# A change to a kernel

A Trainium2 kernel in raw Bass. Each change is traced through the code before it is run; then its result is given, and at the end why.

## The inputs

From the reference program:

~~~python
D_MODEL = 2048
BATCH = 1
SEQ = 256
DEPTH = 4
CHUNK = 64
Q_BLOCK = 128
N_MIXERS = 3
N_A = (DEPTH + 2) // 3
N_B = (DEPTH + 1) // 3
N_C = DEPTH // 3
PLE_DIM = 256
ROPE_THETA = 10000.0
EPS = 1e-6
DA_HEAD_DIM = 128
DA_V_DIM = 2 * DA_HEAD_DIM
DA_HEADS = D_MODEL // DA_V_DIM
DA_WIDTH = DA_HEADS * DA_V_DIM
MLA_NOPE = 128
MLA_ROPE = 64
MLA_V = 128
MLA_HEADS = D_MODEL // MLA_V
MLA_Q_RANK = 512
MLA_KV_RANK = 512
MLA_WIDTH = MLA_HEADS * MLA_V
LRU_WIDTH = D_MODEL
LRU_BLOCKS = 8
LRU_BLOCK = LRU_WIDTH // LRU_BLOCKS
CONV_WIDTH = 4
LRU_C = 8.0
F32 = jnp.float32
DEPTH_2 = 2
N_A_LAYERS = DEPTH_2 // 2
N_B_LAYERS = DEPTH_2 - N_A_LAYERS
SSD_EXPAND = 2
SSD_D_INNER = SSD_EXPAND * D_MODEL
SSD_HEAD_DIM = 64
SSD_N_HEADS = SSD_D_INNER // SSD_HEAD_DIM
SSD_N_GROUPS = 8
SSD_HEADS_PER_GROUP = SSD_N_HEADS // SSD_N_GROUPS
SSD_D_STATE = 128
SSD_CONV_W = 4
SSD_CHUNK = 256
SSD_BC_DIM = SSD_N_GROUPS * SSD_D_STATE
SSD_CONV_DIM = SSD_D_INNER + 2 * SSD_BC_DIM
def setup_inputs(seed=0):
    out = dict(first_inputs(seed))
    for name, value in second_inputs(seed + 1).items():
        if name != "x":
            out[name + "_2"] = value
    return out
def setup_inputs(seed=0):
    import zlib
    import numpy as np
    out = dict(_drawn_inputs(seed))
    spreads = {}
    factors = {'a_lambda_k1': 5.25,
     'a_lambda_q2': 3.025,
     'b_cq_norm': 8.0,
     'b_ckv_norm': 8.0,
     'b_q_nope_norm': 8.0,
     'b_q_rope_norm': 8.0,
     'b_k_nope_norm': 8.0,
     'b_k_rope_norm': 8.0,
     'c_b_a': 41.33,
     'c_b_x': 8.0,
     'ple_norm': 3.669,
     'ada_b_2': 8.0,
     'ln_g_2': 3.936,
     'ln_b_2': 4.018,
     'a_conv_b_2': 8.0,
     'a_D_2': 64.0,
     'a_norm_g_2': 26.151}
    for name, (base, spread) in spreads.items():
        noise = np.random.default_rng([zlib.crc32(name.encode()), seed]).standard_normal(out[name].shape)
        drawn = base * np.exp(spread * noise) if base else spread * noise
        out[name] = __import__('jax').numpy.asarray(drawn.astype(out[name].dtype))
    for name, factor in factors.items():
        out[name] = (out[name] * factor).astype(out[name].dtype)
    return out
~~~

## The kernel

This version passes the check below. Parts that the changes do not touch are left out, as marked.

~~~python
from contextlib import ExitStack, contextmanager
import math
import numpy as np
import concourse.bass as bass
from concourse import mybir
F32 = mybir.dt.float32
F32R = mybir.dt.float32r
I32 = mybir.dt.int32
ALU = mybir.AluOpType
ACT = mybir.ActivationFunctionType
AX = mybir.AxisListType
MUL, ADD, SUB, MAX, MIN = ALU.mult, ALU.add, ALU.subtract, ALU.max, ALU.min
P = 128
SEQ = 256
D = 2048
DT = D // P
DEPTH = 4
SLOT = 16
HALF = SLOT // 2 * P
RAW, SPLIT = 4, 2
A_HEADS = 8
B_PAIRS = 8
# ... lines 23 to 41 left out
NVEC = _at
# ... lines 43 to 46 left out
_at = 0
for _name, _n in CONST_PARTS:
# ... lines 49 to 54 stand in the diff
    def __init__(self, counts, who):
        self.k, self.i, self.per, self.bank = {}, None, {}, 0
        self.counts, self.who = counts, who
    def at(self, name, more=0):
        k = self.k.get(name, 0) + more
        n = self.per.get(name, 0)
        if self.i is None or n == 0:
            return max(k, 0)
        return self.i * n + k
    def next(self, name, n=1):
        self.k[name] = self.k.get(name, 0) + n
        return self.at(name)
# ... lines 67 to 71 left out
    def loop(self, eng, name, first, last):
        per = self.counts.get((self.who, name), {})
        start = dict(self.k)
        with eng.Fori(first, last) as i:
            self.i, self.per = i, per
            for n, v in per.items():
                self.k[n] = self.k.get(n, 0) - first * v
            inside = dict(self.k)
            yield i
            seen = {n: v - inside.get(n, 0) for n, v in self.k.items() if v != inside.get(n, 0)}
        self.i, self.per = None, {}
        assert seen == per, (self.who, name, seen)
        self.k = {n: start.get(n, 0) + (last - first) * seen.get(n, 0) for n in set(start) | set(seen)}
# ... lines 85 to 91 stand in the diff
    def sem(name):
        return ctx.enter_context(nc.semaphore(name))
    h = sb("h", [P, DT, SEQ])
    raw = [sb(f"w_raw{n}", [P, SLOT * P]) for n in range(RAW)]
    w_hi = [sb(f"w_hi{n}", [P, SLOT * P], F32R) for n in range(SPLIT)]
    w_lo = [sb(f"w_lo{n}", [P, SLOT * P], F32R) for n in range(SPLIT)]
    p_hi, p_lo = sb("p_hi", [P, DT, SEQ], F32R), sb("p_lo", [P, DT, SEQ], F32R)
    q_hi, q_lo = sb("q_hi", [P, DT, SEQ], F32R), sb("q_lo", [P, DT, SEQ], F32R)
    c_hi, c_lo = sb("c_hi", [P, 8, SEQ], F32R), sb("c_lo", [P, 8, SEQ], F32R)
    vec = sb("vec", [P, NVEC])
# ... lines 102 to 104 left out
    rstd = sb("rstd", [P, SEQ])
    acc = sb("acc", [P, SEQ])
    sq = sb("sq", [P, 2, SEQ])
    rsn = sb("rsn", [P, 3, SEQ])
# ... lines 109 to 115 left out
    def view(at, *shape):
        n = int(np.prod(shape))
        assert at + n <= scratch.shape[1], (at + n, scratch.shape)
        v = scratch[:, at:at + n]
        if len(shape) == 2:
            v = v.rearrange("p (a b) -> p a b", a=shape[0])
        if len(shape) == 3:
            v = v.rearrange("p (a b c) -> p a b c", a=shape[0], b=shape[1])
        return v
    G = [ctx.enter_context(nc.psum_tensor(f"g{n}", [P, 512], F32)) for n in range(2)]
    bN = ctx.enter_context(nc.psum_tensor("norm_bank", [P, 512], F32))
    bR = ctx.enter_context(nc.psum_tensor("rope_bank", [P, 512], F32))
    bT = ctx.enter_context(nc.psum_tensor("turn_bank", [P, 512], F32))
    bS = [ctx.enter_context(nc.psum_tensor(f"score_bank{n}", [P, 512], F32)) for n in range(2)]
    bO = ctx.enter_context(nc.psum_tensor("out_bank", [P, 512], F32))
    small_in = sem("small_in")
    h_in = sem("h_in")
    p_in = sem("p_in")
    landed = [sem(f"landed{n}") for n in range(RAW)]
    hi_ready, lo_ready = sem("hi_ready"), sem("lo_ready")
    half_used = sem("half_used")
    tile_done, tile_taken = sem("tile_done"), sem("tile_taken")
    x_hi, x_lo = sem("x_hi"), sem("x_lo")
    res_ready = sem("res_ready")
    squared, summed = sem("squared"), sem("summed")
    norm_summed, factor_ready = sem("norm_summed"), sem("factor_ready")
    rot_done, rot_read = sem("rot_done"), sem("rot_read")
    scaled, cos_done, roped = sem("scaled"), sem("cos_done"), sem("roped")
    turn_done, turn_read = sem("turn_done"), sem("turn_read")
    scored, score_read, maxed, exped = sem("scored"), sem("score_read"), sem("maxed"), sem("exped")
    weighted, mixed, mixed_read, y_ready = sem("weighted"), sem("mixed"), sem("mixed_read"), sem("y_ready")
# ... lines 147 to 153 stand in the diff
    soft_in, soft_out = sem("soft_in"), sem("soft_out")
    gates_in, gates_out, chain_in, chain_out = sem("gates_in"), sem("gates_out"), sem("chain_in"), sem("chain_out")
    gated, conv_done = sem("gated"), sem("conv_done")
    ada_in, ada_z, ada_out, mod_ready = sem("ada_in"), sem("ada_z"), sem("ada_out"), sem("mod_ready")
    swap_in, dt_ready, conved = sem("swap_in"), sem("dt_ready"), sem("conved")
    masked, rows_done, rows_read, decayed = sem("masked"), sem("rows_done"), sem("rows_read"), sem("decayed")
    m_ready, yd_done, s_y_ready, s_sq = sem("m_ready"), sem("yd_done"), sem("s_y_ready"), sem("s_sq")
    s_sum, cb_done, cb_read, gluon = sem("s_sum"), sem("cb_done"), sem("cb_read"), sem("gluon")
# ... lines 162 to 166 left out
    def K(name, n=None, rows=P):
        a = CON[name]
        w = dict(CONST_PARTS)[name] if n is None else n
        return con[0:rows, a:a + w]
# ... lines 171 to 173 left out
    at = 0
# ... lines 175 to 181 left out
    gz = view(at, 2, SEQ); at += 2 * SEQ
    zc = view(at, 2, SEQ); at += 2 * SEQ
# ... lines 184 to 193 stand in the diff
    bsk = view(7 * SEQ, 2, SEQ)
    b_pe = view(9 * SEQ, SEQ)
# ... lines 196 to 214 left out
    s_y = view(8 * SEQ, 4, SEQ)
# ... lines 216 to 234 left out
        c = Steps(counts, "sp")
# ... lines 236 to 252 left out
    def _(pe):
        c = Steps(counts, "pe")
        def slot():
            c.next("slot")
            pe.wait_ge(lo_ready, c.at("slot") * 2 + -1)
            return (c.k["slot"] - 1) % SPLIT
        def second_half():
            pe.wait_ge(lo_ready, c.at("slot") * 2)
        def tile(w, blocks, hi, lo, ks, fresh=False, arriving=0):
# ... lines 262 to 277 left out
        def norm(mats, srcs, need, value):
            pe.wait_ge(factor_ready, c.at("norm"))
            pe.wait_ge(need, value)
            for n, s in enumerate(srcs):
                last = pe.matmul(bN[:, 0:SEQ], mats, s, start=n == 0, stop=n == len(srcs) - 1)
            last.then_inc(norm_summed, 1)
            c.next("norm")
# ... lines 285 to 305 left out
        def square_tiles(hi, lo, arriving=0):
            w = slot()
            tile(w, range(SLOT), hi, lo, range(SLOT), arriving=arriving)
        def mod_slot(m, fresh=False):
# ... lines 310 to 324 left out
        def mod_columns():
            pe.wait_ge(tile_taken, c.at("tile"))
            g = G[c.bank]
            c.bank ^= 1
            for e in range(2):
# ... lines 330 to 351 stand in the diff
                    square_tiles(*y)
            gates(*x)
        def a_turn_weights():
            turn([sm[:, 0, 0:P], sm[:, 0, P:2 * P], sm[:, 0, 2 * P:3 * P]], weighted, c.next("weighted"))
        def a_mix():
            pe.wait_ge(turn_read, c.at("turn"))
            pe.wait_ge(y_ready, c.at("mixed"))
# ... lines 359 to 362 left out
                                 start=False, stop=True)
# ... lines 364 to 370 stand in the diff
                if first and j == 0:
# ... lines 372 to 396 left out
        def layer_a(x, y):
            hi, lo = x
# ... lines 399 to 409 stand in the diff
            c.bank = 0
            mod_slot(0, fresh=True)
# ... lines 412 to 460 left out
        def layer_b(x, y):
            hi, lo = x
            for n in range(9):
# ... lines 464 to 466 left out
                if n in (4, 8):
                    c.next("sq_head", 4)
                    norm(K("avg_512"), [b_csq[:, n - 4 + m] for m in range(4)], sq_head, c.k["sq_head"])
            norm(K("avg_64"), [bsq[:, 0]], sq_head, c.next("sq_head"))
            rotate(b_cs[:, 0], K("swap_64"))
# ... lines 472 to 486 stand in the diff
                if n == 0:
                    model_norm()
            with c.loop(pe, "c_in", 1, 3):
                for _ in range(4):
                    square_tiles(*x)
            for g in range(5):
                if g < 4:
                    w = slot()
                    pe.wait_ge(x_lo, c.next("x", 5 if g == 3 else 1))
                    for n in range(8):
                        k = 4 * (g % 2) + 2 * (n // 4)
# ... lines 498 to 505 stand in the diff
            pe.wait_ge(masked, c.next("rows"))
            pe.wait_ge(rows_read, c.at("rows", -1))
            ones = K("ones")
            pe.matmul(bR[:, 0:SEQ], ones[0:64], s_acm[0], start=True, stop=True)
            pe.matmul(bS[1][:, 0:SEQ], ones[64:P], s_acm[1], start=True, stop=True).then_inc(rows_done, 1)
# ... lines 511 to 598 left out
        def d_head(prev, first=False):
# ... lines 600 to 635 left out
        for layer in range(DEPTH):
# ... lines 637 to 646 left out
    def _(act):
        c = Steps(counts, "act")
        def link(ins):
            ins.then_inc(act_step, 1)
            act.wait_ge(act_step, c.next("act"))
# ... lines 652 to 654 left out
        def hi_ahead(half, ahead=2):
            k = c.k["slot"] + ahead - 1
            cols = slice(half * HALF, (half + 1) * HALF)
            if half == 0:
                act.wait_ge(landed[k % RAW], c.fours("slot", ahead - 1) * 16)
            act.activation(w_hi[k % SPLIT][:, cols], raw[k % RAW][:, cols], ACT.Copy).then_inc(hi_ready, 1)
# ... lines 661 to 665 left out
        def tick(tiles=1, read=False):
            c.next("slot")
            if tiles == 1:
                act.wait_ge(half_used, c.next("half"))
            else:
                act.wait_ge(tile_done, c.at("tile", (tiles + 1) // 2))
            hi_ahead(0)
            act.wait_ge(tile_done, c.next("tile", tiles))
            hi_ahead(1)
            if read:
                act.wait_ge(tile_taken, c.at("tile"))
        def tail(n, hi, gain, sem_, value, par):
            hold(sem_, value)
            act.activation(hi[:, n], h[:, n], ACT.Copy, scale=gain).then_inc(x_hi, 1)
            hold(summed, c.at("sum", -1))
            act.activation(sq[:, par], h[:, n], ACT.Square).then_inc(squared, 1)
            c.next("sum")
        def factor(dst, eps="eps_6"):
            act.wait_ge(factor_ready, c.at("norm"))
# ... lines 685 to 702 stand in the diff
                            act.wait_ge(res_ready, c.next("res"))
                        else:
                            tail(i * 4 + (8 * half + j), hi, vec[:, bass.ds(i * 4 + (gain_at + 8 * half + j), 1)],
                                 res_ready, c.next("res"), j % 2)
                    for j in range(4):
                        tick()
                        sigmoid(zg[:, j % 2], clamped, c.next("clamped"))
                        if j:
                            finish(j - 1)
# ... lines 712 to 717 stand in the diff
                    tail(i * 4 + j, x[0], vec[:, bass.ds(i * 4 + (a + j), 1)], tile_taken, c.at("tile"), j % 2)
            factor(rstd[:])
            gates(y[0], VEC["norm_gain"] + (layer + 1) * DT, layer == DEPTH - 1)
        def turned(dst, src):
            act.wait_ge(turn_done, c.next("turn"))
# ... lines 723 to 737 left out
        def a_head(y, i, prev, first):
            for j in range(8):
# ... lines 740 to 744 left out
                if j in (1, 2, 3, 4):
                    factor(rsn[:, (j - 1) % 2])
                if j == 1 and prev:
                    turned(pt, bT[:, 0:384])
# ... lines 749 to 755 stand in the diff
                    turned(vtok[:, :, (j - 5) * P:(j - 4) * P], bT[:, 0:SEQ].rearrange("p (a b) -> p a b", a=2))
                if j in (6, 7):
                    sigmoid(zc[:, j - 6], clamped, c.next("clamped"))
                if j == 7:
                    a_softmax()
                if j % 2 == 0:
                    tick()
                if j in (3, 7):
                    c.next("tile")
# ... lines 765 to 777 stand in the diff
            act.activation(dst, src, ACT.Square).then_inc(sq_head, 1)
        def b_y_hi(y, i):
            hold(y_ready, c.next("y"))
            act.activation(y[0][:, bass.ds(i * 2, 2), :], b_yo.rearrange("p (a b) -> p a b", a=2), ACT.Copy).then_inc(x_hi, 1)
# ... lines 782 to 788 stand in the diff
                squares(bsq[:, n], bq[:, n])
            tick()
# ... lines 791 to 802 left out
            sigmoid(b_zc[:, 0], clamped, c.next("clamped"))
            if prev:
                b_y_hi(y, i - 1)
# ... lines 806 to 811 stand in the diff
                               accum_out=tiny[:, 8 + 2 * s:9 + 2 * s])
                last = act.activation(b_sm[:, s, P:384], b_sm[:, s, P:384], ACT.Exp, bias=tiny[:, 5 + 2 * s:6 + 2 * s],
                                      accum_out=tiny[:, 9 + 2 * s:10 + 2 * s])
            last.then_inc(exped, 1)
            c.next("tile")
        def layer_b(layer, x, y):
            for n in range(9):
# ... lines 819 to 826 left out
                else:
                    squares(bsq[:, 0], b_cs[:, 0])
                if n == 4:
                    factor(b_rq)
# ... lines 831 to 841 stand in the diff
        def softplus(e, u, w, l):
            act.wait_ge(soft_in, c.next("soft"))
            act.activation(e, u, ACT.Exp, scale=-1.0).then_inc(soft_out, 1)
# ... lines 845 to 866 left out
        def layer_c(layer, x, y):
# ... lines 868 to 876 left out
            for g in range(5):
# ... lines 878 to 884 left out
                for j in range(4):
# ... lines 886 to 892 left out
                    if g < 4 and j == 0:
# ... lines 894 to 903 stand in the diff
            act.activation(c_hi[:, 0:2], p_raw, ACT.Copy).then_inc(p_hi_ready, 1)
        def modulated(hi, at, norm=False):
            for i in range(4):
                for j in range(4):
# ... lines 908 to 910 left out
                    act.activation(hi[:, n], h[:, n], ACT.Identity, bias=mod[:, bass.ds(i * 4 + (at + j), 1)],
                                   scale=mod[:, bass.ds(i * 4 + (at + DT + j), 1)]).then_inc(x_hi, 1)
# ... lines 913 to 1019 left out
        for n, (sin, half) in enumerate(((sin_a, cos_a), (sin_b, cos_b))):
# ... lines 1021 to 1026 left out
        link(act.activation(b, b, ACT.Exp, scale=-1.0))
        link(act.activation(b, b, ACT.Ln, bias=1.0))
        act.activation(b, b, ACT.Exp, scale=-1.0).then_inc(ada_z, 1)
# ... lines 1030 to 1046 left out
        for layer in range(DEPTH):
# ... lines 1048 to 1057 left out
    def _(dve):
        c = Steps(counts, "dve")
        def link(ins):
            ins.then_inc(dve_step, 1)
            dve.wait_ge(dve_step, c.next("dve"))
        def lo_half(half, ahead=2):
            k = c.k["slot"] + ahead - 1
            cols = slice(half * HALF, (half + 1) * HALF)
            dve.wait_ge(hi_ready, c.at("slot", ahead) * 2 + (half - 1) if half == 0 else c.at("slot", ahead) * 2)
            dve.tensor_tensor(w_lo[k % SPLIT][:, cols], raw[k % RAW][:, cols], w_hi[k % SPLIT][:, cols], SUB).then_inc(lo_ready, 1)
        def begin():
            c.next("slot")
            lo_half(0)
        def take():
            dve.wait_ge(tile_done, c.next("tile"))
            g = G[c.bank][:, 0:SEQ]
            c.bank ^= 1
            return g
# ... lines 1076 to 1084 left out
        def mod_columns(i, at):
            two = lambda base: bass.ds(i * 4 + (base + at), 2)
            dve.tensor_tensor(mod[:, two(0)], take()[:, 0:2], vec[:, two(VEC["ada_b"])], ADD).then_inc(tile_taken, 1)
        def tail(n, x, gain):
            dve.wait_ge(x_hi, c.next("x"))
            dve.scalar_tensor_tensor(x[1][:, n], h[:, n], gain, x[0][:, n], MUL, SUB).then_inc(x_lo, 1)
        def factor():
# ... lines 1092 to 1128 stand in the diff
                for j in range(4):
                    n = i * 4 + j
                    begin()
                    g = take()
                    dve.tensor_tensor(h[:, n], g, h[:, n], ADD).then_inc(tile_taken, 1)
# ... lines 1134 to 1153 left out
        def a_finish(j):
            factor()
            for e in range(2):
                last = dve.tensor_tensor(gz[:, e], gz[:, e], rsn[:, 2], MUL)
            link(last)
            for e in range(2):
                last = dve.scalar_tensor_tensor(yo[:, e * SEQ:(e + 1) * SEQ], bO[:, e * SEQ:(e + 1) * SEQ],
                                                tiny[:, 16 + 2 * j + e:17 + 2 * j + e], gz[:, e], MUL, MUL)
            last.then_inc(y_ready, 1)
            dve.wait_ge(y_ready, c.next("y"))
# ... lines 1164 to 1167 left out
        def a_head(y, i, prev, first, jl):
            for j in range(8):
# ... lines 1170 to 1203 left out
                if j == 7:
# ... lines 1205 to 1212 left out
                    last.then_inc(maxed, 1)
                if j % 2 == 0:
                    mod_tick(j // 2)
                if j in (3, 7):
                    mod_columns(i, 64 * jl + j // 2 - 1)
# ... lines 1218 to 1230 stand in the diff
        def b_scale(buf, gain, fac):
            dve.scalar_tensor_tensor(buf, buf, gain, fac, MUL, MUL).then_inc(scaled, 1)
            c.next("scaled")
        def rope(dst, sin, other):
            dve.wait_ge(rot_done, c.next("rot"))
# ... lines 1236 to 1239 left out
        def b_finish():
# ... lines 1241 to 1244 left out
            dve.wait_ge(mixed, c.next("mixed"))
            dve.tensor_tensor(b_yo, bO[:], b_gz.rearrange("p a b -> p (a b)"), MUL).then_inc(y_ready, 1)
            dve.wait_ge(y_ready, c.next("y"))
        def b_y_lo(y, i):
# ... lines 1249 to 1255 stand in the diff
            for n in range(3):
                g = take()
                dve.wait_ge(weighted, c.at("exped"))
# ... lines 1259 to 1292 left out
            begin()
            g = take()
# ... lines 1295 to 1300 stand in the diff
            dve.wait_ge(score_read, c.at("scored"))
            for s in range(2):
                dve.tensor_reduce(tiny[:, 4 + 2 * s:5 + 2 * s], b_sm[:, s, 0:P], AX.X, MAX, negate=True)
                last = dve.tensor_reduce(tiny[:, 5 + 2 * s:6 + 2 * s], b_sm[:, s, P:384], AX.X, MAX, negate=True)
            last.then_inc(maxed, 1)
# ... lines 1306 to 1313 left out
        def layer_b(layer, x, y):
            for n in range(9):
# ... lines 1316 to 1321 left out
                if n < 8:
                    name = "b_cq_norm" if n < 4 else "b_ckv_norm"
                    dve.wait_ge(x_hi, c.next("x"))
                    dve.scalar_tensor_tensor(c_lo[:, n], b_cs[:, n % 2], V(name, n % 4), c_hi[:, n], MUL, SUB).then_inc(x_lo, 1)
                    dve.wait_ge(x_lo, c.at("x"))
            c.next("norm", 2)
            factor()
            b_scale(b_cs[:, 0], V("b_kr"), rsn[:, 0])
# ... lines 1330 to 1340 stand in the diff
            out_and_gates(layer, x, y)
        def softplus(z, e, u, w, l, out):
            dve.scalar_tensor_tensor(u, z, -1.0, z, MUL, MAX).then_inc(soft_in, 1)
            dve.wait_ge(soft_out, c.next("soft"))
            dve.tensor_scalar(u, e, 1.0, None, ADD).then_inc(soft_in, 1)
# ... lines 1346 to 1371 left out
        def layer_c(layer, x, y):
# ... lines 1373 to 1393 left out
            def finish(n):
                dve.wait_ge(sig_ready, c.next("sig"))
                link(dve.tensor_tensor(c_gz[:, n % 2], c_gz[:, n % 2], c_zc[:, n % 2], MUL))
                dve.tensor_tensor(c_gz[:, n % 2], c_gz[:, n % 2], xc[:, n], MUL).then_inc(gated, 1)
            def low(n):
                dve.wait_ge(x_hi, c.next("x"))
                dve.tensor_tensor(y[1][:, n], c_gz[:, n % 2], y[0][:, n], SUB).then_inc(x_lo, 1)
                dve.wait_ge(x_lo, c.at("x"))
# ... lines 1402 to 1406 left out
            for g in range(5):
                if g < 4:
                    c.next("slot")
                    for n in range(8):
                        t_ = take()
                        m = 2 * (n // 4) + n % 2
                        bias = V("c_b_x" if n % 4 > 1 else "c_b_a", 4 * g + m)
# ... lines 1414 to 1417 left out
                for j in range(4):
# ... lines 1419 to 1422 left out
                    else:
# ... lines 1424 to 1427 left out
                        t_ = take()
                        dve.tensor_tensor(c_gz[:, j % 2], t_, rstd[:], MUL).then_inc(tile_taken, 1)
# ... lines 1430 to 1435 stand in the diff
                        c_split(g + 1)
# ... lines 1437 to 1440 left out
                if g:
# ... lines 1442 to 1448 stand in the diff
        def split_p(layer):
            dve.wait_ge(p_hi_ready, c.next("p"))
            dve.tensor_tensor(c_lo[:, 0:2], p_raw, c_hi[:, 0:2], SUB).then_inc(p_ready, 1)
# ... lines 1452 to 1564 left out
                def low(j):
                    n = i * 4 + j
                    x1 = ln_c[:, j]
                    link(dve.tensor_scalar(x1, h[:, n], mod[:, bass.ds(i * 4 + (64 + j), 1)],
                                           mod[:, bass.ds(i * 4 + (48 + j), 1)], MUL, ADD))
                    dve.wait_ge(x_hi, c.next("x"))
                    dve.tensor_tensor(q_lo[:, n], x1, q_hi[:, n], SUB).then_inc(x_lo, 1)
                    if j == 3:
                        dve.wait_ge(x_lo, c.at("x"))
# ... lines 1574 to 1718 left out
        for n, layer in enumerate((0, 3)):
# ... lines 1720 to 1733 left out
        for layer in range(DEPTH):
# ... lines 1735 to 1746 left out
    def _(pool):
        c = Steps(counts, "pool")
        def add_squares(j, n_first):
            pool.wait_ge(squared, c.next("sq"))
            if n_first:
                pool.wait_ge(norm_summed, c.at("model_norm"))
                pool.tensor_copy(acc[:], sq[:, j % 2]).then_inc(summed, 1)
            else:
                pool.wait_ge(summed, c.at("sq", -1))
                pool.tensor_tensor(acc[:], acc[:], sq[:, j % 2], ADD).then_inc(summed, 1)
# ... lines 1757 to 1764 left out
        def clamp(dst, src):
            pool.wait_ge(tile_taken, c.at("tile"))
# ... lines 1767 to 1776 stand in the diff
                            c.next("tile")
                            clamp(zg[:, j % 2], zg[:, j % 2])
                    continue
                for q in range(2):
                    for j in range(4):
                        c.next("tile")
                        clamp(zg[:, j % 2], zg[:, j % 2])
                        if j:
                            add_squares(j - 1, half == 0 and q == 0 and j == 1)
                    add_squares(3, False)
        def out_and_gates(layer):
            sixteen_squares(c.k["norm"])
            c.next("tile", DT)
# ... lines 1790 to 1795 stand in the diff
                if j in (2, 3, 4, 5):
                    n = j - 2
                    pool.wait_ge(scaled, c.next("scaled"))
# ... lines 1799 to 1804 left out
        def layer_a(layer):
            c.next("norm")
            a_head(False)
# ... lines 1808 to 1817 stand in the diff
        def b_pair(prev):
            pool.wait_ge(scaled, c.next("scaled", 3))
            cosine(bq[:, 2])
            c.next("scaled", 2)
            for s in range(2):
                c.next("tile", 12 if s == 0 else 2)
                clamp(b_zc[:, s], b_gz[:, s])
            c.next("tile")
            c.next("turn", 3 if prev else 1)
        def layer_b(layer):
            c.next("norm")
            c.next("tile", 9)
            pool.wait_ge(scaled, c.next("scaled"))
            cosine(b_cs[:, 0])
            b_pair(False)
# ... lines 1833 to 1842 stand in the diff
            c.next("tile", DT - 4)
            for g in range(5):
                c.next("tile", 8 if 0 < g < 4 else 12 if g == 0 else 0)
# ... lines 1846 to 1854 stand in the diff
            pool.wait_ge(sig_ready, c.next("sig"))
            pool.tensor_tensor(buf, buf, s_zc[n % 2], MUL).then_inc(gluon, 1)
            c.next("gluon")
        def s_mask_rows(i, par, m):
            pool.wait_ge(rows_done, c.at("rows"))
# ... lines 1860 to 1911 left out
        def layer_d():
# ... lines 1913 to 1919 left out
            def s_gate():
# ... lines 1921 to 1923 left out
                pool.tensor_scalar(d_zc[:], d_gz[:], SIG_MIN, None, MAX).then_inc(clamped, 1)
                c.next("gluon")
                pool.wait_ge(sig_ready, c.next("sig"))
                pool.tensor_tensor(d_gz[:], d_gz[:], d_zc[:], MUL).then_inc(gluon, 1)
            head()
# ... lines 1929 to 1934 stand in the diff
            elif layer == 1:
# ... lines 1936 to 1949 left out
def _ple_slots(w_out, w_gate, w_proj):
    proj = _slots(_blocks(w_proj).reshape(-1, P, P))
    gate = _square_slots(w_gate)
    return [proj[0:1], _square_slots(w_out), gate[0:8], proj[1:2], gate[8:16]]
def _layout(i):
    slots = []
    ada = i["ada_w_2"].reshape(2, 2, 8, P, 24, SEQ).transpose(0, 4, 1, 3, 2, 5).reshape(96, P, SLOT * P)
    for layer in range(DEPTH):
        j = layer // 3
        if layer in (0, 3):
# ... lines 1960 to 2011 left out
    two = lambda v: np.concatenate([v, v])
# ... lines 2013 to 2117 left out
~~~

## The check

Each version is built for the chip and then run in the instruction-level simulator with its race detector on. The run must end, and the outputs must be finite and agree with the reference within bounds. A version can fail by a data race, a semaphore race, a deadlock, NaN or inf, wrong values, a read of memory that it has not written, or a refusal by the build. The simulator fills memory that was never written with NaN and refuses most reads of bytes that still belong to an earlier tile.

## Change 1, to the kernel above

~~~diff
--- before.py
+++ after.py
@@ -49,6 +49,43 @@
     CON[_name] = _at
     _at += _n
 NCON = _at
+PER_LOOP = {
+    ('sp', 'slots'): {'slot': 4},
+    ('pe', 'a_heads'): {'slot': 12, 'tile': 14, 'norm': 5, 'sq_head': 4, 'scaled': 4, 'rot': 4, 'turn': 3, 'roped': 4, 'score_read': 2, 'weighted': 1, 'mixed': 1, 'mixed_read': 1},
+    ('pe', 'outs'): {'tile': 4, 'slot': 4},
+    ('pe', 'gates'): {'tile': 4, 'slot': 4},
+    ('pe', 'b_pairs'): {'sq_head': 5, 'weighted': 1, 'score_read': 2, 'rot': 1, 'tile': 15, 'slot': 8, 'norm': 3, 'turn': 3, 'scaled': 5, 'roped': 1, 'mixed': 1},
+    ('pe', 'c_in'): {'tile': 4, 'slot': 4},
+    ('pe', 's_pairs'): {'tile': 36, 'slot': 28, 'norm': 2, 'turn': 8, 'x': 2, 'gluon': 20, 'cb': 2, 'rows': 8, 'yd': 8, 's_sum': 8},
+    ('pe', 'd_pairs'): {'weighted': 2, 'score_read': 6, 'tile': 20, 'mixed': 2, 'slot': 20, 'turn': 12},
+    ('pe', 'd_out'): {'tile': 8, 'slot': 4},
+    ('act', 'start'): {'sum': 4},
+    ('act', 'a_heads'): {'act': 9, 'slot': 12, 'norm': 5, 'half': 12, 'tile': 14, 'turn': 3, 'clamped': 2, 'sig': 2, 'maxed': 1, 'mixed': 1, 'y': 1},
+    ('act', 'outs'): {'tile': 4, 'sum': 4, 'half': 4, 'slot': 4},
+    ('act', 'gates'): {'half': 4, 'act': 8, 'clamped': 4, 'tile': 4, 'sum': 4, 'slot': 4, 'sig': 4, 'res': 4},
+    ('act', 'b_pairs'): {'tile': 15, 'y': 1, 'half': 6, 'act': 7, 'clamped': 2, 'slot': 8, 'norm': 3, 'maxed': 1, 'turn': 3, 'sig': 2},
+    ('act', 'c_in'): {'tile': 4, 'half': 4, 'slot': 4},
+    ('act', 'gates_last'): {'tile': 4, 'res': 4, 'half': 4, 'act': 8, 'clamped': 4, 'slot': 4, 'sig': 4},
+    ('act', 's_pairs'): {'tile': 36, 'y': 2, 'half': 20, 'act': 42, 'clamped': 20, 'slot': 28, 'norm': 2, 'sig': 20, 'rows': 8, 's_y': 8},
+    ('act', 'd_pairs'): {'tile': 20, 'y': 2, 'half': 20, 'act': 4, 'clamped': 2, 'slot': 20, 'maxed': 2, 'turn': 12, 'sig': 2},
+    ('act', 'd_out'): {'tile': 8, 'slot': 4},
+    ('dve', 'start'): {'x': 4},
+    ('dve', 'a_heads'): {'dve': 6, 'x': 1, 'slot': 12, 'tile': 14, 'norm': 5, 'scaled': 4, 'rot': 4, 'sig': 2, 'scored': 2, 'exped': 1, 'y': 1},
+    ('dve', 'outs'): {'tile': 4, 'x': 4, 'slot': 4},
+    ('dve', 'gates'): {'tile': 4, 'slot': 4, 'sig': 4, 'dve': 4, 'x': 4, 'res': 4},
+    ('dve', 'b_pairs'): {'exped': 1, 'tile': 15, 'scaled': 5, 'y': 1, 'dve': 2, 'scored': 2, 'x': 1, 'mixed': 1, 'rot': 1, 'slot': 8, 'norm': 3, 'sig': 2},
+    ('dve', 'c_in'): {'tile': 4, 'dve': 12, 'slot': 4},
+    ('dve', 'gates_last'): {'tile': 4, 'res': 4, 'dve': 4, 'slot': 4, 'sig': 4},
+    ('dve', 's_pairs'): {'tile': 36, 'y': 2, 'dve': 64, 'x': 2, 'slot': 28, 'norm': 2, 'turn': 8, 'glued': 20, 'gluon': 20, 'cb': 2, 'rows': 8, 'yd': 8},
+    ('dve', 'd_pairs'): {'exped': 2, 'tile': 20, 'y': 2, 'dve': 4, 'scored': 6, 'x': 2, 'mixed': 2, 'slot': 20, 'gluon': 2},
+    ('dve', 'd_out'): {'tile': 8, 'slot': 4},
+    ('pool', 'squares'): {'sq': 4},
+    ('pool', 'a_heads'): {'tile': 14, 'scaled': 4, 'sig': 2, 'turn': 3},
+    ('pool', 'b_pairs'): {'scaled': 5, 'turn': 3, 'sig': 2, 'tile': 15},
+    ('pool', 'gates_last'): {'sig': 4, 'tile': 4},
+    ('pool', 's_pairs'): {'norm': 2, 'sig': 20, 'gluon': 20, 'cb': 2, 'rows': 8, 'decayed': 8, 's_sq': 8},
+    ('pool', 'd_heads'): {'tile': 10, 'gluon': 1, 'sig': 1},
+}
 A_SLOTS = 8 * A_HEADS
 PLE_SLOTS = 1 + DT + 8 + 1 + 8
 class Steps:
@@ -85,7 +122,7 @@
 def program(nc, t, counts):
     ctx = ExitStack()
     with ctx:
-        _program(nc, ctx, t, counts)
+        _program(nc, ctx, t, PER_LOOP)
 def _program(nc, ctx, t, counts):
     def sb(name, shape, dt=F32):
         return ctx.enter_context(nc.sbuf_tensor(name, shape, dt))
@@ -147,7 +184,7 @@
     clamped, sig_ready = sem("clamped"), sem("sig_ready")
     trig_in, trig_out = sem("trig_in"), sem("trig_out")
     lam_in, lam_sum, lam_exp, lam_ready = sem("lam_in"), sem("lam_sum"), sem("lam_exp"), sem("lam_ready")
-    p_ready, p_hi_ready = sem("p_ready"), sem("p_hi_ready")
+    p_ready, p_hi_ready, proj_done = sem("p_ready"), sem("p_hi_ready"), sem("proj_done")
     sq_head = sem("sq_head")
     dve_step, act_step = sem("dve_step"), sem("act_step")
     act_passed, pool_passed = sem("act_passed"), sem("pool_passed")
@@ -184,10 +221,10 @@
     sm = view(at, 2, 384); at += 768
     pt = sm[:, 1]
     yo = view(at, 512); at += 512
-    proj = view(0, 8, SEQ)
     zg = view(8 * SEQ, 2, SEQ)
     sg = view(10 * SEQ, 2, SEQ)
-    p_raw = view(13 * SEQ, 2, SEQ)
+    p_raw = sq[:]
+    proj_banks = [[bS[0], bS[1], bR, bT], [bO, bS[0], bS[1], bR]]
     bq = view(0, 3, SEQ)
     bk = view(3 * SEQ, 2, SEQ)
     bv = view(5 * SEQ, 2, SEQ)
@@ -330,22 +367,39 @@
                 last = pe.matmul(g[:, e:e + 1], acc[0:2, e * P:(e + 1) * P], K("ones", 1, rows=2), start=True, stop=True)
             last.then_inc(tile_done, 1)
             c.next("tile")
-        def proj_slot(fresh=False):
-            w = slot()
-            pe.wait_ge(p_ready, c.at("p"))
-            for n in range(8):
-                tile(w, [2 * n, 2 * n + 1], c_hi, c_lo, [0, 1], fresh=fresh and n == 0)
+        def proj_half(half, w, tiles):
+            for n in tiles:
+                if n == 4:
+                    second_half()
+                g = proj_banks[half][n // 2][:, n % 2 * SEQ:(n % 2 + 1) * SEQ]
+                for k in range(2):
+                    wh, wl = [x[w][:, (2 * n + k) * P:(2 * n + k + 1) * P] for x in (w_hi, w_lo)]
+                    pe.matmul(g, wh, c_hi[:, k], start=k == 0, stop=False)
+                    pe.matmul(g, wh, c_lo[:, k], start=False, stop=False)
+                    last = pe.matmul(g, wl, c_hi[:, k], start=False, stop=k == 1)
+                if n == 3:
+                    last.then_inc(half_used, 1)
+            if n == 7:
+                last.then_inc(proj_done, 1)
         def gates(hi, lo):
             for n in range(8):
                 square_tiles(hi, lo, arriving=DT if n == 0 else 0)
                 if n == 0:
                     model_norm()
-            proj_slot()
+            w = slot()
+            pe.wait_ge(y_ready, c.at("mixed"))
+            proj_half(1, w, (0, 1))
+            for two in (2, 4, 6):
+                pe.wait_ge(res_ready, c.next("res", 2))
+                proj_half(1, w, (two, two + 1))
+            c.next("res", 10)
             with c.loop(pe, "gates", 0, 2):
                 for _ in range(4):
                     square_tiles(hi, lo)
-        def out_and_gates(y, x):
+        def out_and_gates(y, x, fresh=False):
             for n in range(4):
+                if n == 0 and fresh:
+                    pe.wait_ge(tile_taken, c.at("tile"))
                 square_tiles(*y, arriving=1 if n == 0 else 0)
             with c.loop(pe, "outs", 1, 4):
                 for _ in range(4):
@@ -364,7 +418,12 @@
             last.then_inc(mixed, 1)
             c.next("mixed")
         def a_norm_out():
-            norm(K("avg_256"), [yo[:, 0:SEQ], yo[:, SEQ:512]], mixed_read, c.next("mixed_read"))
+            pe.wait_ge(turn_read, c.at("turn"))
+            pe.wait_ge(mixed_read, c.next("mixed_read"))
+            for n in range(2):
+                last = pe.matmul(bT[:, 0:SEQ], K("avg_256"), yo[:, n * SEQ:(n + 1) * SEQ], start=n == 0, stop=n == 1)
+            last.then_inc(norm_summed, 1)
+            c.next("norm")
         def a_head(hi, lo, prev, first):
             for j in range(8):
                 square_tiles(hi, lo, arriving=DT if first and j == 0 else 0)
@@ -399,11 +458,16 @@
             a_head(hi, lo, False, True)
             with c.loop(pe, "a_heads", 1, A_HEADS):
                 a_head(hi, lo, True, False)
-            c.next("p")
-            proj_slot()
+            pe.wait_ge(p_ready, c.next("p"))
+            w = slot()
+            pe.wait_ge(score_read, c.at("score_read"))
+            pe.wait_ge(rot_read, c.at("rot"))
+            proj_half(0, w, range(6))
             a_turn_weights()
             a_mix()
             a_norm_out()
+            pe.wait_ge(factor_ready, c.at("norm"))
+            proj_half(0, w, (6, 7))
             c.next("x", A_HEADS)
             out_and_gates(y, x)
         def b_pair(hi, lo, prev):
@@ -472,15 +536,20 @@
             c.next("roped")
             pe.wait_ge(x_lo, c.next("x", 8))
             b_pair(hi, lo, False)
-            with c.loop(pe, "b_pairs", 1, B_PAIRS):
+            with c.loop(pe, "b_pairs", 1, B_PAIRS - 1):
                 b_pair(hi, lo, True)
+            b_pair(hi, lo, True)
             c.bank = 0
-            c.next("p")
-            proj_slot(fresh=True)
+            pe.wait_ge(p_ready, c.next("p"))
+            w = slot()
+            pe.wait_ge(score_read, c.at("score_read"))
+            proj_half(0, w, range(4))
             b_turn_weights()
             b_mix()
+            pe.wait_ge(turn_read, c.at("turn"))
+            proj_half(0, w, range(4, 8))
             c.next("x", B_PAIRS)
-            out_and_gates(y, x)
+            out_and_gates(y, x, fresh=True)
         def layer_c(x, y):
             for n in range(4):
                 square_tiles(*x, arriving=DT if n == 0 else 0)
@@ -498,8 +567,8 @@
                         tile(w, [2 * n, 2 * n + 1], c_hi, c_lo, [k, k + 1])
                 for _ in range(4):
                     square_tiles(*x)
-            c.next("p")
-            proj_slot()
+            pe.wait_ge(p_ready, c.next("p"))
+            proj_half(0, slot(), range(8))
             c.next("x", DT - 4)
             out_and_gates(y, x)
         def s_rows(m):
@@ -685,18 +754,27 @@
             act.wait_ge(norm_summed, c.next("norm"))
             link(act.activation(bN[:, SEQ:], bN[:, 0:SEQ], ACT.Ln, bias=K(eps)))
             act.activation(dst, bN[:, SEQ:], ACT.Exp, scale=-0.5).then_inc(factor_ready, 1)
+        def factor_out():
+            act.wait_ge(factor_ready, c.at("norm"))
+            act.wait_ge(norm_summed, c.next("norm"))
+            link(act.activation(bT[:, SEQ:], bT[:, 0:SEQ], ACT.Ln, bias=K("eps_6")))
+            act.activation(rsn[:, 2], bT[:, SEQ:], ACT.Exp, scale=-0.5).then_inc(factor_ready, 1)
         def sigmoid(buf, sem_, value):
             act.wait_ge(sem_, value)
             link(act.activation(buf, buf, ACT.Exp, scale=-1.0))
             link(act.activation(buf, buf, ACT.Ln, bias=1.0))
             act.activation(buf, buf, ACT.Exp, scale=-1.0).then_inc(sig_ready, 1)
             c.next("sig")
-        def p_slot(layer):
-            tick(8)
+        def p_slot():
+            c.next("slot")
+            act.wait_ge(half_used, c.next("half"))
+            hi_ahead(0)
+            act.wait_ge(proj_done, c.next("proj"))
+            hi_ahead(1)
         def gates(hi, gain_at, last):
             for half in range(2):
                 if half:
-                    tick(8)
+                    p_slot()
                 with c.loop(act, "gates_last" if last else "gates", 0, 2) as i:
                     def finish(j):
                         if last:
@@ -712,6 +790,7 @@
                     finish(3)
         def out_and_gates(layer, x, y):
             a = VEC["ple_norm"] + layer * DT
+            act.wait_ge(p_ready, c.at("p"))
             with c.loop(act, "outs", 0, 4) as i:
                 for j in range(4):
                     tick()
@@ -749,7 +828,7 @@
                 if j == 2 and prev:
                     a_square_out()
                 if j == 3 and prev:
-                    factor(rsn[:, 2])
+                    factor_out()
                 if j == 4 and prev:
                     a_y_hi(y, i - 1)
                 if j in (5, 6):
@@ -765,13 +844,13 @@
         def layer_a(layer, x, y):
             factor(rstd[:])
             a_head(y, 0, False, True)
+            split_p(layer)
             with c.loop(act, "a_heads", 1, A_HEADS) as i:
                 a_head(y, i, True, False)
-            split_p(layer)
-            tick(8)
             turned(pt, bT[:, 0:384])
             a_square_out()
-            factor(rsn[:, 2])
+            factor_out()
+            p_slot()
             a_y_hi(y, A_HEADS - 1)
             out_and_gates(layer, x, y)
         def squares(dst, src):
@@ -782,7 +861,7 @@
         def b_turned():
             turned(b_sm[:, 0], bT[:, 0:384])
             turned(b_sm[:, 1], bR[:, 0:384])
-        def b_pair(y, i, prev):
+        def b_pair(y, i, prev, p_of=None):
             tick()
             tick(3, read=True)
             for n in range(3):
@@ -806,6 +885,8 @@
             tick()
             tick()
             sigmoid(b_zc[:, 1], clamped, c.next("clamped"))
+            if p_of is not None:
+                split_p(p_of)
             act.wait_ge(maxed, c.next("maxed"))
             for s in range(2):
                 act.activation(b_sm[:, s, 0:P], b_sm[:, s, 0:P], ACT.Exp, bias=tiny[:, 4 + 2 * s:5 + 2 * s],
@@ -831,11 +912,11 @@
             factor(b_rkv)
             factor(rsn[:, 0])
             b_pair(y, 0, False)
-            with c.loop(act, "b_pairs", 1, B_PAIRS) as i:
+            with c.loop(act, "b_pairs", 1, B_PAIRS - 1) as i:
                 b_pair(y, i, True)
-            split_p(layer)
-            tick(8)
+            b_pair(y, B_PAIRS - 1, True, layer)
             b_turned()
+            p_slot()
             b_y_hi(y, B_PAIRS - 1)
             c.next("mixed", B_PAIRS)
             out_and_gates(layer, x, y)
@@ -894,10 +975,11 @@
                         c_decay()
                     if g < 4 and j == 1:
                         c_scale()
+                    if g == 4 and j == 0:
+                        split_p(layer)
                 if g:
                     y_high(4 * g - 1)
-            split_p(layer)
-            tick(8)
+            p_slot()
             out_and_gates(layer, x, y)
         def split_p(layer):
             act.wait_ge(p_in, 16 * (c.next("p")))
@@ -1092,37 +1174,35 @@
             dve.wait_ge(factor_ready, c.next("norm"))
         def p_slot():
             c.next("slot")
-            for n in range(8):
-                g = take()
-                dve.tensor_copy(proj[:, n], g).then_inc(tile_taken, 1)
             lo_half(0)
             lo_half(1)
         def gates(x, gain_at, last):
             for half in range(2):
                 if half:
                     p_slot()
-                with c.loop(dve, "gates_last" if last else "gates", 0, 2) as i:
-                    def finish(j):
-                        n = i * 4 + (8 * half + j)
-                        dve.wait_ge(sig_ready, c.next("sig"))
-                        link(dve.tensor_tensor(sg[:, j % 2], zg[:, j % 2], proj[:, i * 4 + j], MUL))
-                        dve.tensor_tensor(h[:, n], h[:, n], sg[:, j % 2], ADD).then_inc(res_ready, 1)
-                        dve.wait_ge(res_ready, c.next("res"))
-                    def low(j):
-                        if not last:
-                            tail(i * 4 + (8 * half + j), x, vec[:, bass.ds(i * 4 + (gain_at + 8 * half + j), 1)])
-                    for j in range(4):
-                        begin()
-                        g = take()
-                        dve.tensor_tensor(zg[:, j % 2], g, rstd[:], MUL).then_inc(tile_taken, 1)
-                        lo_half(1)
-                        if j > 0:
-                            finish(j - 1)
-                        if j > 1:
-                            low(j - 2)
-                    finish(3)
-                    low(2)
-                    low(3)
+                def finish(j):
+                    n = 8 * half + j
+                    proj = proj_banks[half][j // 2][:, j % 2 * SEQ:(j % 2 + 1) * SEQ]
+                    dve.wait_ge(sig_ready, c.next("sig"))
+                    link(dve.tensor_tensor(sg[:, j % 2], zg[:, j % 2], proj, MUL))
+                    dve.tensor_tensor(h[:, n], h[:, n], sg[:, j % 2], ADD).then_inc(res_ready, 1)
+                    dve.wait_ge(res_ready, c.next("res"))
+                def low(j):
+                    n = 8 * half + j
+                    if not last:
+                        tail(n, x, vec[:, gain_at + n:gain_at + n + 1])
+                for j in range(8):
+                    begin()
+                    g = take()
+                    dve.tensor_tensor(zg[:, j % 2], g, rstd[:], MUL).then_inc(tile_taken, 1)
+                    lo_half(1)
+                    if j > 0:
+                        finish(j - 1)
+                    if j > 1:
+                        low(j - 2)
+                finish(7)
+                low(6)
+                low(7)
         def out_and_gates(layer, x, y):
             a = VEC["ple_norm"] + layer * DT
             with c.loop(dve, "outs", 0, 4) as i:
@@ -1218,13 +1298,13 @@
         def layer_a(layer, x, y):
             jl = 0 if layer == 0 else 1
             a_head(y, 0, False, True, jl)
+            split_p(layer)
             with c.loop(dve, "a_heads", 1, A_HEADS) as i:
                 a_head(y, i, True, False, jl)
-            split_p(layer)
             a_silu(1)
             a_weigh(jl)
+            a_finish(jl)
             p_slot()
-            a_finish(jl)
             a_y_lo(y, A_HEADS - 1)
             c.next("mixed", A_HEADS)
             out_and_gates(layer, x, y)
@@ -1249,7 +1329,7 @@
             dve.wait_ge(x_hi, c.next("x"))
             y2 = bass.ds(i * 2, 2)
             dve.tensor_tensor(y[1][:, y2, :], b_yo.rearrange("p (a b) -> p a b", a=2), y[0][:, y2, :], SUB).then_inc(x_lo, 1)
-        def b_pair(y, i, prev):
+        def b_pair(y, i, prev, p_of=None):
             c.bank = 0
             mod_tick(0)
             c.next("slot")
@@ -1295,6 +1375,8 @@
             dve.tensor_tensor(b_gz[:, 1], g, rstd[:], MUL).then_inc(tile_taken, 1)
             mod_columns(i, 34)
             lo_half(1)
+            if p_of is not None:
+                split_p(p_of)
             for s in range(2):
                 dve.wait_ge(scored, c.next("scored"))
                 dve.scalar_tensor_tensor(b_sm[:, s], bS[s][:, 0:384], 192 ** -0.5, K("mask"), MUL, ADD).then_inc(score_read, 1)
@@ -1330,11 +1412,11 @@
             rope(b_kpe, sin_b[:], b_t2)
             dve.wait_ge(roped, c.at("rot"))
             b_pair(y, 0, False)
-            with c.loop(dve, "b_pairs", 1, B_PAIRS) as i:
+            with c.loop(dve, "b_pairs", 1, B_PAIRS - 1) as i:
                 b_pair(y, i, True)
+            b_pair(y, B_PAIRS - 1, True, layer)
             b_weigh()
             c.bank = 0
-            split_p(layer)
             p_slot()
             b_finish()
             b_y_lo(y, B_PAIRS - 1)
@@ -1430,6 +1512,8 @@
                         lo_half(1)
                         if j:
                             finish(n - 1)
+                    if g == 4 and j == 0:
+                        split_p(layer)
                     if g < 4 and j == 0:
                         c_exponent(g)
                     if g < 3 and j == 0:
@@ -1442,7 +1526,6 @@
                     finish(4 * g - 1)
                     low(4 * g - 2)
                     low(4 * g - 1)
-            split_p(layer)
             dve.wait_ge(x_lo, c.at("x"))
             p_slot()
             out_and_gates(layer, x, y)
@@ -1767,10 +1850,11 @@
             pool.sem_inc(pool_passed, 1)
             pool.tensor_scalar(dst, src, SIG_MIN, None, MAX).then_inc(clamped, 1)
             c.next("sig")
+        def load_p(layer):
+            pool.wait_ge(summed, c.at("sq"))
+            pool.dma_start(p_raw, t["p"][layer]).then_inc(p_in, 16)
         def gates(last):
             for half in range(2):
-                if half:
-                    c.next("tile", 8)
                 if last:
                     with c.loop(pool, "gates_last", 0, 2):
                         for j in range(4):
@@ -1790,6 +1874,8 @@
             c.next("norm")
             c.k["model_norm"] = c.k["norm"]
             gates(layer == DEPTH - 1)
+            if layer < DEPTH - 1:
+                load_p(layer + 1)
         def a_head(prev):
             for j in range(8):
                 c.next("tile")
@@ -1808,10 +1894,7 @@
             with c.loop(pool, "a_heads", 1, A_HEADS):
                 a_head(True)
             c.next("norm", 5 * A_HEADS)
-            pool.wait_ge(turn_read, c.at("turn"))
             c.next("turn")
-            pool.dma_start(p_raw, t["p"][layer]).then_inc(p_in, 16)
-            c.next("tile", 8)
             out_and_gates(layer)
         def cosine(src):
             pool.tensor_tensor(b_t2, src, cos_b[:], MUL).then_inc(cos_done, 1)
@@ -1833,10 +1916,7 @@
             with c.loop(pool, "b_pairs", 1, B_PAIRS):
                 b_pair(True)
             c.next("norm", 3 + 3 * B_PAIRS)
-            pool.wait_ge(turn_read, c.at("turn"))
             c.next("turn", 2)
-            pool.dma_start(p_raw, t["p"][layer]).then_inc(p_in, 16)
-            c.next("tile", 8)
             out_and_gates(layer)
         def layer_c(layer):
             c.next("norm")
@@ -1846,9 +1926,6 @@
                 for j in range(4 if g else 0):
                     c.next("tile")
                     clamp(c_zc[:, j % 2], c_gz[:, j % 2])
-            pool.wait_ge(gated, DT)
-            pool.dma_start(p_raw, t["p"][layer]).then_inc(p_in, 16)
-            c.next("tile", 8)
             out_and_gates(layer)
         def s_silu(n):
             buf = s_bc[n] if n < 2 else s_xv[n % 2] if n < 6 else s_z[:, n - 6]
@@ -1929,6 +2006,7 @@
             with c.loop(pool, "d_heads", 1, DIL_HEADS):
                 head()
         sixteen_squares(0)
+        load_p(0)
         for layer in range(DEPTH):
             if layer in (0, 3):
                 layer_a(layer)
~~~

### Trace

1. The diff, hunk by hunk.
 - `PER_LOOP` replaces the passed `counts`; every `Steps` loop now checks against it.
 - `proj_done` is a new semaphore.
 - SBUF `proj` goes; `p_raw` becomes `sq[:]`; `proj_banks` names bS[0], bS[1], bR, bT for half 0 and bO, bS[0], bS[1], bR for half 1.
 - PE: `proj_half` replaces `proj_slot`; `gates` waits on `y_ready` and `res_ready`; `a_norm_out` moves from bN to bT; the layer calls are reordered; the last b pair is peeled; `fresh` moves to `out_and_gates`.
 - ACT: `factor_out` on bT; `p_slot` on `half_used` and `proj_done`; a `p_ready` wait before `outs`; `split_p` earlier.
 - DVE: `p_slot` without takes; `gates` loses its loop and becomes `for j in range(8)`, reading PSUM; `split_p` earlier.
 - Pool: `load_p` after the squares; eight-tile steps and the old waits go.

2. `p_raw` over `sq`. Question: can the DMA or the later squares collide? `load_p` has `pool.wait_ge(summed, c.at("sq"))`, so every square has been written by ACT and added by Pool. ACT next writes `sq` in `outs`, after `act.wait_ge(p_ready, c.at("p"))`, which follows the DVE subtraction that reads `p_raw`, itself after the ACT copy through `p_hi_ready`. The reuse is ordered.

3. Weight slot of a projection. `proj_half` uses blocks 2n+k, so tiles 0..3 use columns 0..HALF and tiles 4..7 the rest. `half_used` rises at n == 3 and `second_half()` is called at n == 4. ACT `p_slot` overwrites the first half after `half_used` and the second after `proj_done`, which rises at n == 7. In layer A the split is 0..5 then 6,7; in gates it is pairs. Both pass n = 3, 4 and 7 once. DVE `lo_half` follows `hi_ready`. Closed.

4. PSUM for half 0 in layer A. Tiles 0..5 fill bS[0], bS[1], bR after `score_read` and `rot_read`. Tiles 6,7 fill bT after `factor_ready`, which `factor_out` raises after its last read of bT. The turn reads of bT come earlier, by `turn_read` in `a_norm_out`. Closed.

5. PSUM for half 1. bO is written after `y_ready`. bS[0] is rewritten after res +2, when half-0 tiles 0,1 have been read; bS[1] after +4; bR after +6. Those are the matching banks, so no bank is overwritten early. Each added product occupies one bank with `start` at k == 0, and the second tile of a bank begins its own group after the first group has closed on the PE queue. Under the Trainium skill's PSUM page the second start clears the bank's bits but not the data, so the finished first tile survives.

6. Tile counts. PE, ACT, DVE and Pool all drop eight tiles per projection, so `tile` stays equal. Eight is even, so the G parity in layer A stands. In layer B the bank is reset, and `fresh` waits for `tile_taken` at the full count before the first out tile. Closed.

7. The reshaped gate loop on DVE, half 0. Previously each trip of four ended with `finish(3)` inside the loop. Now trip j does `begin()`, `take()`, the multiply, `lo_half(1)`, then `finish(j - 1)`. So `finish(3)` is issued only after `begin()` and `take()` of j = 4. ACT keeps `c.loop(act, "gates_last" if last else "gates", 0, 2)` with four `tick()`s and `finish(3)` at the end of every trip. Question: do the two orders still interlock?

8. Semaphore arithmetic for `begin()`. Let s be the slot number after `c.next("slot")`. DVE `lo_half(0)` waits `hi_ready >= c.at("slot", 2) * 2 - 1`, that is 2(s+2)-1. ACT at its tick s writes slot index s+1 and increments `hi_ready`. Before tick s, slot indices 0..s are converted, giving 2(s+1); `hi_ahead(0)` of tick s makes it 2(s+1)+1 = 2(s+2)-1. With s = 1 both give 5. So DVE's `begin()` for slot s needs the first half of ACT's tick for the same slot.

9. First trips. j = 0: ACT ticks, DVE begins, takes, writes `zg[0]`; Pool clamps; ACT gives the sigmoid. j = 1: ACT ticks and gives sigmoid 1, then `finish(0)` waits for res 1; DVE begins j = 1, takes, and issues `finish(0)`, raising res 1. j = 2 and j = 3 go the same way. After j = 3 DVE has done `finish(2)`, so res stands at 3 for the layer.

10. Trip j = 4. ACT, after its own `finish(2)`, runs `finish(3)` at the end of its first trip. That is `tail(..., res_ready, c.next("res"), ...)`, whose activation reads `h[:, n]` and which starts with `hold(sem_, value)`; on the last layer it is a plain `act.wait_ge(res_ready, c.next("res"))`. It needs res 4. DVE is at `begin()` of j = 4, needing `hi_ready` from ACT's fifth tick. That tick is behind ACT's `finish(3)` in program order; DVE's increment of res 4 is behind `begin()`. Each waits for the other.

11. Could another party break the cycle? `res_ready` rises only in DVE `finish`, and the `hi_ready` count needed here only in ACT's `hi_ahead(0)`. PE already has two slots ahead and can raise `half_used`, but ACT is not yet at the wait that uses it. The body of `hold` is left out; even if it were not a plain wait, the last layer's explicit wait makes the same cycle. Both engine queues are strict FIFO under the Trainium skill's TensorE page, so neither can pass its wait.

12. Other counts. For 'gates', ACT sees res 4, slot 4, sig 4 per trip, matching `PER_LOOP`, so no builder assertion stops it earlier. The unused DVE entries do no harm.

13. Weighing. Steps 2 to 6 give no earlier fault in the printed lines. The cycle of steps 8 to 10 depends on no timing and is met in the first layer's first gate half. The forecast is that the run halts there with ACT waiting on `res_ready` and DVE on `hi_ready`.

Verdict before the run: it deadlocks (chance of passing: 4 in 100).

### Result

The version deadlocked.

~~~text
DeadlockException: Deadlock detected!
simulate(): machine quiescent with 10 timeline(s) still parked — deadlock:
  Core 0: DVE waits for ACT, ACT waits for DVE.
  The program has branches, so an instruction said to be still to come may never run.
  Core 0: DVE is stuck at I-23586 (TensorTensor, kernel.py:1149): hi_ready (Sem107) is 238 and must be >= 239. ACT I-17910 (Activation, kernel.py:729) adds 1 on each pass of its loop, and ACT is stuck in that loop at I-18067; 473 more instructions would add to it.
  Core 0: ACT is stuck at I-18067 (EventSemaphore, just before kernel.py:748): res_ready (Sem114) is 3 and must be >= 4. DVE I-23594 (TensorTensor, kernel.py:1188) would add 1, but comes 4 instructions after I-23586, where DVE is stuck; 60 more instructions would add to it.
  Core 0: SP is stuck at I-31359 (FusedRegOps, just before kernel.py:284): lo_ready (Sem108) is 238 and must be >= 240. DVE I-23586 (TensorTensor, kernel.py:1149) would add 1, but DVE is stuck at it; 529 more instructions would add to it.
  Core 0: PE is stuck at I-2191 (EventSemaphore, just before kernel.py:308): lo_ready (Sem108) is 238 and must be >= 239. DVE I-23586 (TensorT
~~~

## Trying a fix

Steps 8 to 10 found it. DVE's `begin()` for j = 4 needs `hi_ready` 239, that is 2(118+2)-1, and sees 238; ACT's `finish(3)` needs `res_ready` 4 and sees 3. DVE must finish each four first, as ACT's loop does. PE's line is cut.

~~~diff
--- before.py
+++ after.py
@@ -1197,11 +1197,12 @@
                     dve.tensor_tensor(zg[:, j % 2], g, rstd[:], MUL).then_inc(tile_taken, 1)
                     lo_half(1)
-                    if j > 0:
+                    if j % 4 > 0:
                         finish(j - 1)
-                    if j > 1:
+                    if j % 4 > 1:
                         low(j - 2)
-                finish(7)
-                low(6)
-                low(7)
+                    if j % 4 == 3:
+                        finish(j)
+                        low(j - 1)
+                        low(j)
         def out_and_gates(layer, x, y):
             a = VEC["ple_norm"] + layer * DT
~~~

DVE now raises res 4 before the fifth `begin()`, so ACT leaves its trip and ticks; each half still gives eight residuals and eight low parts, and the bank for each product is unchanged. PE's waits for 2, 4 and 6 residuals still precede its overwrites. The remaining risk is a fault the halt hid: the reuse of `sq`, the peeled pair of layer B, or a PSUM bank in later layers, some of whose lines are left out. Chance of passing: 82 in 100.

The patched version passed the check.

The pass confirms that the patched order ends without a race or wrong values; it was not run on a chip. The patch cures the fault. It gives up DVE's overlap of `finish(3)` with the next `begin()`, but keeps the flattened loop and the PSUM products. "DVE must finish each four first" is too strong: ACT could defer its `finish(3)` instead, with Pool's `add_squares(3, False)` deferred outside the last layer.

## Why change 1 failed

The rule comes from code and message: a wait never ends when the increment it still lacks lies behind another engine's wait, and the increment which that wait lacks lies behind this one. Before the change DVE's `finish(3)` ran inside each trip of four, followed only by `low(2)` and `low(3)`, ahead of the next `begin()`. The Trainium skill's TensorE page gives ACT and DVE strict FIFO queues, so a chip would hang too (not run).

The trace in hindsight. Steps 7 to 10 decided it, and they hold: the formula in step 8 and the count of 3 in step 9 recount correctly.

Step 11 left the body of `hold` open; the message settles it, since ACT is stopped on `res_ready` in the first layer, where the tail is taken. Its remark that PE is two slots ahead also fits: PE's wait is the one for slot 120, while DVE's `begin()` is that of slot 118. The trace did not examine Pool's `add_squares(3, False)`, which the patched version leaves where it fits ACT's order. The doubts closed in steps 2 to 6 concern lines that stand unchanged in the patched version, which passed.

To carry over. When a loop on one engine is flattened so that a deferred step moves past the next trip's first wait, check that the increment which that wait needs does not lie, on another engine or through a chain of engines, behind a wait for the deferred step. If it does, keep the step ahead of the wait, or move the other engine's wait behind the increment that it holds back.
